# A change to a kernel

A Trainium2 kernel in raw Bass. Each change is traced through the code before it is run; then its result is given, and at the end why.

## The inputs

From the reference program:

~~~python
D_MODEL = 1024
BATCH = 1
SEQ = 256
DEPTH = 2
DEC_BATCH = 8
DEC_SEQ = 1
PAST_LEN = 1024
PAGE_SIZE = 128
PLE_DIM = 256
SSD_EXPAND = 2
SSD_D_INNER = SSD_EXPAND * D_MODEL
SSD_HEADDIM = 64
SSD_HEADS = SSD_D_INNER // SSD_HEADDIM
SSD_GROUPS = 4
SSD_HPG = SSD_HEADS // SSD_GROUPS
SSD_STATE = 128
SSD_CONV = 4
SSD_CHUNK = 128
SSD_CONV_DIM = SSD_D_INNER + 2 * SSD_GROUPS * SSD_STATE
SSD_IN_DIM = SSD_D_INNER + SSD_CONV_DIM + SSD_HEADS
NSA_HEADS = 16
NSA_KV_HEADS = 4
NSA_REP = NSA_HEADS // NSA_KV_HEADS
NSA_HEAD_DIM = D_MODEL // NSA_HEADS
NSA_BLOCK = 64
NSA_TOP_BLOCKS = 16
NSA_WINDOW = 512
NSA_QBLK = 16
NSA_KV_SLOTS = 4
NSA_IN_DIM = NSA_HEADS * NSA_HEAD_DIM + 6 * NSA_KV_HEADS * NSA_HEAD_DIM + 3 * NSA_HEADS
N_EXPERTS = 16
N_EXPERT_GROUPS = 4
EXPERTS_PER_GROUP = N_EXPERTS // N_EXPERT_GROUPS
MOE_TOP_K = 2
D_FF_EXPERT = 512
N_SSD_LAYERS = (DEPTH + 1) // 2
N_NSA_LAYERS = DEPTH // 2
DEEPNORM_ALPHA = (2.0 * DEPTH) ** 0.25
LN_EPS = 1e-5
~~~

The reference program's inputs, by name, type and shape:

~~~text
x_prompt: float32 [1, 256, 1024]
x_sample: float32 [8, 1, 1024]
state_ssm: float32 [1, 8, 32, 64, 128]
state_conv: float32 [1, 8, 3, 3072]
cache_kv: float32 [1, 80, 128, 4, 4, 64]
cache_win: float32 [1, 8, 512, 2, 4, 64]
page_table: int32 [8, 8]
p_prompt: float32 [2, 1, 256, 256]
p_sample: float32 [2, 8, 1, 256]
ssd_w_in: float32 [1, 1024, 5152]
ssd_conv_w: float32 [1, 4, 3072]
ssd_conv_b: float32 [1, 3072]
ssd_dt_bias: float32 [1, 32]
ssd_a_log: float32 [1, 32]
ssd_d: float32 [1, 32]
ssd_norm_g: float32 [1, 2048]
ssd_w_out: float32 [1, 2048, 1024]
nsa_w_in: float32 [1, 1024, 2608]
nsa_pos_w: float32 [1, 2, 64, 4]
nsa_w_out: float32 [1, 1024, 1024]
ln1_g: float32 [2, 1024]
ln1_b: float32 [2, 1024]
ln2_g: float32 [2, 1024]
ln2_b: float32 [2, 1024]
router_w: float32 [1024, 16]
router_bias: float32 [16]
moe_w_gate: float32 [2, 16, 1024, 512]
moe_w_up: float32 [2, 16, 1024, 512]
moe_w_down: float32 [2, 16, 512, 1024]
ple_proj: float32 [2, 256, 1024]
ple_gate: float32 [2, 1024, 1024]
~~~

## The kernel

This version passes the check below. Parts that the changes do not touch are left out, as marked.

~~~python
from contextlib import ExitStack
import numpy as np
import concourse.bass as bass
from concourse import mybir
F32 = mybir.dt.float32
I32 = mybir.dt.int32
ALU = mybir.AluOpType
ACT = mybir.ActivationFunctionType
AX = mybir.AxisListType
P = 128
D = 1024
KD = D // P
SEQ = 256
DB = 8
T = SEQ + DB
# ... lines 16 to 19 left out
JC = CD // P
AH, AKV, REP, BLK, WIN, PAST, PAGE = 16, 4, 4, 64, 512, 1024, 128
NPG = PAST // PAGE
NBP = PAST // BLK
QS = 64 ** -0.5
KVT = 6 * AKV * 64 // P
NE, FF, EG = 16, 512, 4
# ... lines 27 to 30 left out
class Chain:
    def __init__(self, sem):
        self.sem, self.n = sem, 0
# ... lines 34 to 37 left out
def trunk(nc, I, O):
    root = ExitStack()
    with root:
        def sem(name):
            return root.enter_context(nc.semaphore(name))
        def keep(name, shape, dt=F32):
            return root.enter_context(nc.sbuf_tensor(name, shape, dt))
        ring = keep("expert_ring", [P, 2, 3 * CH])
        ring_b, ring_c = keep("expert_ring_b", [P, 2 * KD * T]), keep("expert_ring_c", [P, CH])
        mixed = keep("gates_and_hidden", [P, NE // 2 * T + 2 * FF])
        xT = keep("xT", [P, KD, T])
        ident = keep("ident", [P, P])
        ones = keep("ones", [P, P])
        m384 = keep("m384", [P, 3 * P])
        lnp = keep("lnp", [P, 2, 4, KD])
        rw = keep("router_w", [P, KD, NE])
        rbias = keep("router_bias", [P, NE])
        epst = keep("eps", [P, 1])
# ... lines 56 to 62 left out
        dve_step, act_step, pool_step = (Chain(sem(n)) for n in ("dve_step", "act_step", "pool_step"))
# ... lines 64 to 74 left out
        proj_done, proj_taken = sem("proj_done"), sem("proj_taken")
        x_rows = [nc.dram_tensor(f"x_rows{L}", [T, D], F32, kind="Internal").ap() for L in range(2)]
        def load_unit(sp, L, n, dst, part=slice(0, CH)):
            i, r = n // 6, n % 6
            src = I[("moe_w_gate", "moe_w_up", "moe_w_down")[r // 2]][NE * L + 2 * i + r % 2] if i < NE // 2 else I["ple_gate"][2 * L + r]
# ... lines 80 to 86 left out
        ld_cmp, c_used = [sem(f"ld_cmp{n}") for n in range(3)], sem("c_used")
# ... lines 88 to 94 left out
        def cmp_multiply(eng, b, a):
            x = cmp_buffer(b)[:, :, a, :].rearrange("p n (c l) -> p n c l", l=BLK)
            return eng.tensor_tensor(x, x, wb[:, a:a + 1, :].unsqueeze(1).to_broadcast([P, NPG, 2, BLK]), ALU.mult)
# ... lines 98 to 106 stand in the diff
        over_sems = [[sem(f"over{L}_{n}") for n in ("ld", "dve", "pe", "act")] for L in range(2)]
        win_out = sem("win_out")
        ssd_sems = []
# ... lines 110 to 112 left out
        with ExitStack() as ssd:
            def sb(name, shape, dt=F32):
                return ssd.enter_context(nc.sbuf_tensor(name, shape, dt))
# ... lines 116 to 143 left out
            early = mixed[:, 0:12 * P]
# ... lines 145 to 161 left out
            pt = [ssd.enter_context(nc.psum_tensor(f"ss{i}", [P, 512], F32)) for i in range(8)]
# ... lines 163 to 169 left out
            o_done, o_taken, d0, t0 = proj_done, proj_taken, JC + 1, 2 * JC + 1
            taken = lambda m: 2 * m + 1
# ... lines 172 to 193 left out
            with nc.Block() as block:
# ... lines 195 to 298 left out
                def _(pool):
# ... lines 300 to 325 left out
                    pool.wait_ge(s_sq, 1)
                    s = zs[:, :, SEQ:T].rearrange("p (g a) t -> p g a t", a=4)
                    pool_step(pool, G.tensor_tensor(s[:, :, 0:2], s[:, :, 0:2], s[:, :, 2:4], ALU.add))
                    G.tensor_tensor(s[:, :, 0], s[:, :, 0], s[:, :, 1], ALU.add).then_inc(s_sum, 1)
                    add_squares(2)
# ... lines 331 to 336 stand in the diff
                    def silu(m):
                        act.wait_ge(conv_done, m)
                        A(cv[:, conv_at[m - 1], :], cacc[:, m % 2, :], ACT.Silu).then_inc(silu_done, 1)
                    def take_z(j):
                        act.wait_ge(z_done, j + 1)
                        A(zs[:, j, :], z_bank[:, 0:T], ACT.Copy).then_inc(z_taken, 1)
# ... lines 343 to 430 left out
                def _(pe):
                    tr, mm = nc.tensor.transpose, nc.tensor.matmul
                    tri = m384[:, 0:P]
# ... lines 434 to 508 left out
                    def y_pair(j):
# ... lines 510 to 516 left out
                        for s in range(2):
                            h, half = 2 * j + s, 64 * s
                            mm(yb[half:half + 64, P:SEQ], xd[:, 1, h * HD:(h + 1) * HD], mm_[:, h % 4, SEQ:3 * P], start=False, stop=True,
                               skip_group_check=True).then_inc(y_done, 1)
# ... lines 521 to 618 left out
                def _(dve):
# ... lines 620 to 771 left out
                    dve_step(dve, V.reciprocal(wst[:], wst[:]))
                    V.tensor_tensor(wb[:], wb[:], wst[:].unsqueeze(2).to_broadcast([P, 4, BLK]), ALU.mult)
                    for m in range(KD):
                        dve.wait_ge(o_done, d0 + m + 1)
# ... lines 776 to 837 stand in the diff
            r_log, r_sig, r_turn, r_gate, r_rank, r_slots, r_xtr, r_xtok, r_idx, r_tok, r_rows, r_got, r_over, r_evac, r_row0, r_row1 = router_sems
            gathered, packed, gu_half, gu_done, silu_ok, hid_ok, turned, ht_ok, down_done, ys_ok, sc_done, acc_ok = moe_sems
            tile3 = [(0, P), (P, P), (SEQ, DB)]
            NF, NP2 = FF // P, NE // 2
            n1, n2, n8 = NP2 * L, 2 * NP2 * L, 8 * NP2 * L
            with ExitStack() as st:
                def sb(name, shape, dt=F32):
                    return st.enter_context(nc.sbuf_tensor(f"{name}{L}", shape, dt))
                ple = sb("ple_projected", [P, KD, T])
                acc = sb("acc", [P, KD, T])
# ... lines 848 to 850 left out
                gto = sb("gates_over", [NE, T])
# ... lines 852 to 854 left out
                xg = sb("x_packed", [P, KD, 2 * CAP])
                sg = sb("silu_gate", [P, FF])
                sel, cmp5, eq5, rank, insel, gs, best = (
                    sb("sel", [P, 3, NE]), sb("cmp", [P, 3, EG, EG, EG]), sb("eq", [P, 3, EG, EG, EG]),
                    sb("rank", [P, 3, NE]), sb("insel", [P, 3, NE]), sb("gs", [P, 3, EG]), sb("best", [P, 3, EG]))
                score, wsum, slot, gover, cmax = sb("score", [P, 3, NE]), sb("wsum", [P, 3]), sb("slot", [P, 3, NE]), sb("gover", [P, 3, NE]), sb("cmax", [1, 1])
# ... lines 861 to 867 stand in the diff
                ohid = over[:, 3 * T:(3 + NF) * T].rearrange("p (f t) -> p f t", f=NF)
                rs, sgm = sgt[:, 0:2, :], sgt[:, 2:4, :]
                gb = [st.enter_context(nc.psum_tensor(f"mg{L}{n}", [P, 512], F32)) for n in range(2)]
# ... lines 871 to 887 stand in the diff
                    n = eng.value_load(most[0:1, 0:1], min_val=0, max_val=T)
                    with eng.If(n > CAP):
                        if first is not None:
                            first()
# ... lines 892 to 895 left out
                with nc.Block() as block:
                    @block.sync
                    def _(sp):
# ... lines 899 to 916 left out
                        def over_load(e):
                            sp.wait_ge(o_dve, NDV * e + 1)
                            for w, name in enumerate(("moe_w_gate", "moe_w_up", "moe_w_down")):
                                src = I[name][bass.ds(NE * L + e, 1)].rearrange("a p n -> (a p) n")
# ... lines 921 to 925 left out
                        if L == 0:
                            load_cmp(sp, 0, page)
                            sp.wait_ge(sc_done, n8 + 8 * NP2)
# ... lines 929 to 932 left out
                        if out is not None:
                            for m in range(0, KD, 2):
                                sp.wait_ge(e_out, KD * L + m + 2)
                                store(sp, out[:, m:m + 2, :], xT[:, m:m + 2, :])
                    @block.tensor
                    def _(pe):
                        tr, mm = nc.tensor.transpose, nc.tensor.matmul
# ... lines 940 to 1006 stand in the diff
                            for q, (t0, n) in enumerate(tile3):
# ... lines 1008 to 1014 stand in the diff
                                for k in range(4):
                                    last = tr(gb[a][:, k * P:(k + 1) * P], xrow[:, i % 2, (4 * a + k) * P:(4 * a + k + 1) * P], ident[:])
                                last.then_inc(gathered, 1)
# ... lines 1018 to 1056 left out
                        def down(i):
                            pe.wait_ge(ht_ok, n1 + i + 1)
                            if i >= 1:
                                pe.wait_ge(ys_ok, n2 + 2 * i)
                            for s in range(2):
                                landed(6 * i + 4 + s)
                            for a in range(2):
                                for k in range(NF):
                                    for s in range(2):
                                        o = k * D + a * 512
                                        last = mm(ob[2 + a][s * CAP:(s + 1) * CAP, :], ht[:, k, s * CAP:(s + 1) * CAP], unit(6 * i + 4 + s)[:, o:o + 512],
                                                  start=k == 0, stop=k == NF - 1)
# ... lines 1069 to 1079 stand in the diff
                                scatter(i - 1)
                            up(i)
                            if i == 0:
# ... lines 1083 to 1086 left out
                            if i < NP2 - 2:
                                slot_token(i + 2, 1, ob[1], T)
                                slot_token(i + 2, 2, ob[1], T).then_inc(r_idx, 1)
# ... lines 1090 to 1111 left out
                        for m in range(KD):
# ... lines 1113 to 1123 left out
                            if m == 0:
                                pe.wait_ge(ln_total, L + 1)
                                mm(hb[0][:, 0:T], ones[:], rs[:, 0, :], start=True, stop=True).then_inc(s_mean, 1)
                            if m == 2:
                                pe.wait_ge(ln_squares, L + 1)
                                mm(hb[1][:, 0:T], ones[:], rs[:, 1, :], start=True, stop=True).then_inc(s_var, 1)
                    @block.scalar
                    def _(act):
                        A_ = nc.scalar.activation
# ... lines 1133 to 1160 stand in the diff
                                act.wait_ge(hid_ok, n1 + i)
                            A_(sg[:], hb[0][:], ACT.Silu).then_inc(silu_ok, 1)
                            if i == 0:
# ... lines 1164 to 1168 left out
                            A_(ht[:].rearrange("p f c -> p (f c)"), ob[0][:], ACT.Copy).then_inc(ht_ok, 1)
# ... lines 1170 to 1186 left out
                        for k in range(KD):
                            act.wait_ge(s_cent, KD * ln_b.use + k + 1)
                            A_(xT[:, k, :], acc[:, k, :], ACT.Square).then_inc(s_sq, 1)
                        act.wait_ge(s_var, ln_b.use + 1)
                        A_(rs[:, 1, :], hb[1][:, 0:T], ACT.Sqrt, scale=1.0 / D, bias=epst[:, 0:1]).then_inc(s_sqrt, 1)
                        A_(sg[0:1, FF - 1:FF], epst[0:1, 0:1], ACT.Sigmoid)
                        for m in range(KD):
                            act.wait_ge(e_evac, KD * L + m + 1)
                            if m >= 2:
                                act.wait_ge(e_out, KD * L + m - 1)
                            A_(sgm[:, m % 2, :], gate_ev[:, m % 2, 0:T], ACT.Sigmoid, bias=gate_ev[:, m % 2, T:T + 1]).then_inc(e_sig, 1)
                            act.wait_ge(s_rs, KD * ln_b.use + m + 1)
# ... lines 1199 to 1211 stand in the diff
                            a = acc[:, 0, :] if k == 1 else rs[:, 0, :]
                            if k < KD - 1:
                                pool_step(pool, G.tensor_tensor(rs[:, 0, :], a, acc[:, k, :], ALU.add))
                            else:
                                G.tensor_tensor(rs[:, 0, :], a, acc[:, k, :], ALU.add).then_inc(ln_total, 1)
                        for k in range(1, KD):
                            pool.wait_ge(s_sq, KD * ln_b.use + k + 1)
                            a = xT[:, 0, :] if k == 1 else rs[:, 1, :]
                            if k < KD - 1:
# ... lines 1221 to 1251 stand in the diff
                        dve_step(dve, V.tensor_scalar(insel[:], rank[:], 1.5, None, ALU.is_lt))
                        dve_step(dve, V.tensor_tensor(rank[:], sel[:], insel[:], ALU.mult))
                        dve_step(dve, V.tensor_reduce(gs[:].rearrange("p q g -> p (q g)"), rank[:].rearrange("p q (g j) -> p (q g) j", j=EG), AX.X, ALU.add))
# ... lines 1255 to 1263 left out
                        V.tensor_tensor(i3, i3, best[:].rearrange("p q g -> p (q g)").unsqueeze(2).to_broadcast([P, 3 * EG, EG]), ALU.mult).then_inc(r_gate, 1)
                        dve.wait_ge(r_gate, 2 * L + 1)
                        dve_step(dve, V.tensor_tensor(rank[:], insel[:], score[:], ALU.mult))
                        dve_step(dve, V.tensor_reduce(wsum[:], rank[:], AX.X, ALU.add))
# ... lines 1268 to 1274 stand in the diff
                        dve_step(dve, i1)
                        def onehot(e0, e1):
                            for q0, q1, n in ((0, 2, P), (2, 3, DB)):
                                V.tensor_tensor(sel1[0:n, q0:q1, e0 * CAP:e1 * CAP].rearrange("p q (e c) -> p q e c", c=CAP),
                                                slot[0:n, q0:q1, e0:e1].unsqueeze(3).to_broadcast([n, q1 - q0, e1 - e0, CAP]),
                                                iota64[0:n, :].unsqueeze(1).unsqueeze(1).to_broadcast([n, q1 - q0, e1 - e0, CAP]), ALU.is_equal).then_inc(r_slots, 1)
                        def slot_gates(i, n, bank, at):
                            V.tensor_copy(idxi[:, i:i + n], bank[:, at:at + 17 * n].rearrange("p (i c) -> p i c", c=17)[:, :, 0]).then_inc(r_tok, 1)
                            V.tensor_copy(idxf[:, i:i + n], bank[:, at:at + 17 * n].rearrange("p (i c) -> p i c", c=17)[:, :, 0])
                            for h in range(2):
                                r = slice(64 * h, 64 * h + 64)
                                i1 = V.tensor_copy(gcol[r, i:i + n], bank[r, at + 1 + 2 * i:at + 1 + 2 * i + 19 * n].rearrange("p (i c) -> p i c", c=19)[:, :, h])
                            dve_step(dve, i1)
                        def scatter_gates(i):
                            return V.tensor_scalar(sgt[:, i, :], iotaT[:], idxf[:, i:i + 1], gcol[:, i:i + 1], ALU.is_equal, ALU.mult)
                        onehot(0, 2)
                        onehot(2, 4)
# ... lines 1292 to 1307 stand in the diff
                                dve.wait_ge(sc_done, n8 + 8 * i + d + 1)
                                if i >= 1:
                                    dve.wait_ge(acc_ok, n8 + 8 * (i - 1) + d + 1)
                                V.tensor_tensor(acc[:, d, :], acc[:, d, :], sc_bank[d % 4][:, 0:T], ALU.add).then_inc(acc_ok, 1)
                        for i in range(NP2):
                            if i >= 1:
                                add(i - 1)
                            dve.wait_ge(silu_ok, n1 + i + 1)
                            dve.wait_ge(gu_done, n2 + 2 * i + 2)
                            if i >= 1:
# ... lines 1318 to 1324 stand in the diff
                            V.memset(gox, 0.0).then_inc(o_dve, 1)
                        def over_add(e):
                            dve.wait_ge(o_dve, NDV * e + 1)
                            V.tensor_scalar(gox, gto[:], ident[0:NE, bass.ds(e, 1)], None, ALU.mult).then_inc(o_dve, 1)
                            for f in range(NF):
                                dve.wait_ge(o_act, NF * e + f + 1)
                                V.tensor_tensor(ohu, hb[1][:, 0:T], osg, ALU.mult).then_inc(o_dve, 1)
                                dve.wait_ge(o_dve, NDV * e + 3 + 2 * f)
                                V.tensor_tensor(ohid[:, f, :], gb[0][:, 0:T], ohu, ALU.mult).then_inc(o_dve, 1)
# ... lines 1334 to 1341 left out
                        V.memset(cmax[:], 0.0).then_inc(r_over, 1)
                        add(NP2 - 1)
                        dve.wait_ge(s_mean, ln_b.use + 1)
                        dve_step(dve, V.tensor_scalar(rs[:, 0, :], hb[0][:, 0:T], 1.0 / D, None, ALU.mult))
                        for k in range(KD):
                            dve.wait_ge(s_gc, KD * ln_b.use + k + 1)
                            V.tensor_tensor(acc[:, k, :], acc[:, k, :], rs[:, 0, :], ALU.subtract).then_inc(s_cent, 1)
                        if L == 0:
                            dve.wait_ge(ld_cmp[cmp_slot(0)], 16 * NPG)
                            for a in range(4):
                                i1 = cmp_multiply(V, 0, a)
# ... lines 1353 to 1359 stand in the diff
                            dve_step(dve, V.tensor_tensor(sgm[:, m % 2, :], sgm[:, m % 2, :], ple[:, m, :], ALU.mult))
                            dve.wait_ge(s_out, KD * ln_b.use + m + 1)
                            V.tensor_tensor(xT[:, m, :], sgm[:, m % 2, :], acc[:, m, :], ALU.add).then_inc(e_out, 1)
                        for m in range(KD):
# ... lines 1364 to 1368 left out
                            V.scalar_tensor_tensor(ev[:, 0:T], rs[:, 0, :], ev[:, T + 1:T + 2], ev[:, 0:T], ALU.mult, ALU.add).then_inc(e_evac, 1)
# ... lines 1370 to 1373 left out
        with ExitStack() as nsa:
            def sb(name, shape, dt=F32):
                return nsa.enter_context(nc.sbuf_tensor(name, shape, dt))
# ... lines 1377 to 1402 left out
            sc, pcn, nb, tmp = sb("s_cmp", [P, NBP]), sb("p_cmp", [P, NBP]), sb("block_bias", [P, NBP]), sb("imp_tmp", [P, NBP])
# ... lines 1404 to 1417 left out
            tile_done, tile_taken, d0, t0 = proj_done, proj_taken, JC + 1 + KD, 2 * JC + 1 + KD
            o_done, o_taken = proj_done, proj_taken
            od0, ot0 = (n + JC + 2 * KD + KVT + 2 for n in (0, JC))
# ... lines 1421 to 1428 left out
            score_done, soft_done, ex_done, wgt_ok, scaled, tr_ok, pts_ok, pv_ok, ot_ok = (
# ... lines 1430 to 1437 left out
            def load_kv(sp, j, page):
                s = KV_SLOT[j]
                for g in range(4):
                    if j < 4:
                        b, table, first = 2 * g + j % 2, "ksel_pages", 4 * (j // 2)
# ... lines 1443 to 1448 left out
                    else:
                        b, table, first = 2 * g + (j - 6) // 3, "vsel_pages", 4 * ((j - 6) % 3)
                    for q in range(4):
                        src = I[table][bass.ds(page[b * NPG + first + q], 1)].rearrange("a p c -> (a p) c")
                        sp.dma_start(kv_buf[s][:, (4 * g + q) * 256:(4 * g + q + 1) * 256], src).then_inc(ld_kv[s], 16)
            with nc.Block() as block:
# ... lines 1455 to 1511 left out
                def _(pool):
# ... lines 1513 to 1516 left out
                            cmp_multiply(nc.gpsimd, b, a).then_inc(c_mult, 1)
                    for u in range(NU):
                        pool.wait_ge(wgt_ok, u + 1)
# ... lines 1520 to 1525 stand in the diff
                    for m in range(NT):
                        c, s = m // 4, (m // 4) % 2
                        if m % 4 == 0:
                            pe.wait_ge(ld_chunk[s], n_base[s] + 16 * (c // 2 + 1))
                        if m >= 8:
                            pe.wait_ge(tile_taken, t0 + m - 7)
# ... lines 1532 to 1536 left out
                    def score(pair):
# ... lines 1538 to 1555 left out
                    def values(pair):
                        i, v = pair // 2, pair % 2
                        ob = pt[4 + i % 2]
# ... lines 1559 to 1568 left out
                        for half in range(2):
                            vw = slice(v * 256 + (2 * (i // 4) + half) * 64, v * 256 + (2 * (i // 4) + half) * 64 + 64)
                            mm(ob[64 * half:64 * half + 64, P:SEQ], vtok[:, 1, vw], pts[:, half, SEQ:3 * P], start=False, stop=v == 1,
                               skip_group_check=True).then_inc(pv_ok, 1)
# ... lines 1573 to 1740 left out
                def _(act):
                    A_ = nc.scalar.activation
# ... lines 1743 to 2006 left out
    tri = (r[:, None] <= r[None, :]).astype(np.float32)
# ... lines 2008 to 2033 left out
def kernel(x_prompt, x_sample, state_ssm, state_conv, cache_kv, cache_win, page_table, p_prompt, p_sample,
# ... lines 2035 to 2083 left out
    I = {n: nc.dram_tensor("in_" + n, a.shape, mybir.dt.from_np(a.dtype), kind="ExternalInput").ap() for n, a in ins.items()}
# ... lines 2085 to 2098 left out
~~~

## The check

Each version is built for the chip and then run in the instruction-level simulator with its race detector on. The run must end, and the outputs must be finite and agree with the reference within bounds. A version can fail by a data race, a semaphore race, a deadlock, NaN or inf, wrong values, a read of memory that it has not written, or a refusal by the build. The simulator fills memory that was never written with NaN and refuses most reads of bytes that still belong to an earlier tile.

## Change 1, to the kernel above

~~~diff
--- before.py
+++ after.py
@@ -98,9 +98,15 @@
         def cmp_sum(eng, b, a):
             x = cmp_buffer(b)[:, :, a, :].rearrange("p n (c l) -> p n c l", l=BLK)
             return eng.tensor_reduce(kcd[:, a, b, :].rearrange("p (n c) -> p n c", c=2), x, AX.X, ALU.add)
+        tile_sum = mixed[:, T:2 * T]
+        def add_tiles(pool, taken):
+            for m in range(1, KD - 1):
+                pool.wait_ge(proj_taken, taken + m + 1)
+                pool_step(pool, nc.gpsimd.tensor_tensor(tile_sum, xT[:, 0, :] if m == 1 else tile_sum, xT[:, m, :], ALU.add))
         def unit_value(L, n):
             return 16 * (L * 8 + n // 8 + 1 + (n >= 8)) if n % 8 < 2 else 16 * (L * 6 + n // 8 + 1)
         ln_sems = [sem("ln_" + n) for n in ("mean", "cent", "sq", "var", "sqrt", "norm", "scaled", "out")]
+        a_small, a_taken = sem("a_small"), sem("a_small_taken")
         ln_total, ln_squares, ln_inv = [sem("ln_" + n) for n in ("total", "squares", "inv")]
         router_sems = [sem("r_" + n) for n in ("log", "sig", "turn", "gate", "rank", "slots", "xtr", "xtok", "idx", "tok", "rows", "got", "over", "evac", "row0", "row1")]
         moe_sems = [sem("m_" + n) for n in ("gather", "packed", "gate_half", "gate_up", "silu", "hid", "turned", "ht", "down", "ys", "scatter", "acc")]
@@ -331,6 +337,7 @@
                     to_end(3)
                     gate(3)
                     add_squares(3)
+                    add_tiles(pool, t0)
                 @block.scalar
                 def _(act):
                     A = nc.scalar.activation
@@ -776,62 +783,11 @@
                         V.scalar_tensor_tensor(xT[:, m, :], xT[:, m, :], ALPHA, o_bank[m][:, 0:T], ALU.mult, ALU.add).then_inc(o_taken, 1)
         nc.clear_and_free_semaphores(ssd_sems)
         class Norm:
-            def __init__(self, L, which, src, sq, rs, pm, pv, sc):
-                self.src, self.sq, self.rs, self.pm, self.pv, self.sc = src, sq, rs, pm, pv, sc
+            def __init__(self, L, which):
                 self.use = 2 * L + which
                 self.g, self.b = lnp[:, L, 2 * which, :], lnp[:, L, 2 * which + 1, :]
-            def pe(self, pe, ready=None, between=None):
-                s_mean, s_cent, s_sq, s_var, s_sqrt, s_rs, s_gc, s_out = ln_sems
-                for k in range(KD):
-                    if ready is not None:
-                        ready(k)
-                    last = nc.tensor.matmul(self.pm[:, 0:T], ones[:], self.src[:, k, :], start=k == 0, stop=k == KD - 1)
-                last.then_inc(s_mean, 1)
-                if between is not None:
-                    between()
-                for k in range(KD):
-                    pe.wait_ge(s_sq, KD * self.use + k + 1)
-                    last = nc.tensor.matmul(self.pv[:, 0:T], ones[:], self.sq[:, k, :], start=k == 0, stop=k == KD - 1)
-                last.then_inc(s_var, 1)
-            def act(self, act, sigmoid_table, first=None, between=None):
-                s_mean, s_cent, s_sq, s_var, s_sqrt, s_rs, s_gc, s_out = ln_sems
-                for k in range(KD):
-                    act.wait_ge(s_cent, KD * self.use + k + 1)
-                    nc.scalar.activation(self.sq[:, k, :], self.src[:, k, :], ACT.Square).then_inc(s_sq, 1)
-                act.wait_ge(s_var, self.use + 1)
-                nc.scalar.activation(self.rs[:, 1, :], self.pv[:, 0:T], ACT.Sqrt, scale=1.0 / D, bias=epst[:, 0:1]).then_inc(s_sqrt, 1)
-                nc.scalar.activation(sigmoid_table, epst[0:1, 0:1], ACT.Sigmoid)
-                if first is not None:
-                    first()
-                for k in range(KD):
-                    if k == 3 and between is not None:
-                        between()
-                    act.wait_ge(s_rs, KD * self.use + k + 1)
-                    nc.scalar.activation(self.src[:, k, :], self.src[:, k, :], ACT.Identity, scale=self.g[:, k:k + 1], bias=self.b[:, k:k + 1]).then_inc(s_out, 1)
-            def dve(self, dve, between=None):
-                s_mean, s_cent, s_sq, s_var, s_sqrt, s_rs, s_gc, s_out = ln_sems
-                V = nc.vector
-                V.tensor_copy(self.sc[:, 0:KD, T:T + 1], self.b.unsqueeze(2))
-                V.memset(self.sc[:, KD, T:T + 1], 1.0)
-                dve.wait_ge(s_mean, self.use + 1)
-                dve_step(dve, V.tensor_scalar(self.rs[:, 0, :], self.pm[:, 0:T], 1.0 / D, None, ALU.mult))
-                for k in range(KD):
-                    V.tensor_tensor(self.src[:, k, :], self.src[:, k, :], self.rs[:, 0, :], ALU.subtract).then_inc(s_cent, 1)
-                for k in range(KD):
-                    dve.wait_ge(s_cent, KD * self.use + k + 1)
-                    V.tensor_scalar(self.sc[:, k, 0:T], self.src[:, k, :], self.g[:, k:k + 1], None, ALU.mult).then_inc(s_gc, 1)
-                dve.wait_ge(s_sqrt, self.use + 1)
-                dve_step(dve, V.reciprocal(self.sc[:, KD, 0:T], self.rs[:, 1, :]))
-                dve.wait_ge(s_sq, KD * self.use + KD)
-                dve.wait_ge(s_gc, KD * self.use + KD)
-                for k in range(KD):
-                    V.tensor_tensor(self.src[:, k, :], self.src[:, k, :], self.sc[:, KD, 0:T], ALU.mult).then_inc(s_rs, 1)
-                    if k == KD // 2 - 1 and between is not None:
-                        between()
             def scaled_ready(self, eng, k):
                 eng.wait_ge(ln_sems[-2], KD * self.use + k + 1)
-            def out_ready(self, eng, k):
-                eng.wait_ge(ln_sems[-1], KD * self.use + k + 1)
         CAP = 64
         def tail(L, out=None):
             ld_p, e_done, e_sig, e_out, e_proj, e_pre, e_evac = ple_sems
@@ -861,7 +817,6 @@
                 route = sb("token_and_gates", [P, 3, 1 + NE])
                 sel1 = sb("slot_onehot", [P, 3, NE * CAP])
                 idxf, idxi, gcol = sb("slot_token", [P, NP2]), sb("slot_token_int", [P, NP2], I32), sb("slot_gate", [P, NP2])
-                scT = sg[0:NE, 0:T]
                 xtok = [xrow[:, 0, :], xrow[:, 1, :], ys[:]]
                 over = xrow[:].rearrange("p a b -> p (a b)")
                 osg, ohu, gox = over[:, 0:T], over[:, T:2 * T], over[0:NE, 2 * T:3 * T]
@@ -871,17 +826,21 @@
                 hb = [st.enter_context(nc.psum_tensor(f"mh{L}{n}", [P, 512], F32)) for n in range(2)]
                 ob = [st.enter_context(nc.psum_tensor(f"mo{L}{n}", [P, 512], F32)) for n in range(4)]
                 scaled = sel1[:].rearrange("p q s -> p (q s)")[:, 0:(KD + 1) * (T + 2)].rearrange("p (k t) -> p k t", k=KD + 1)
-                log_ev = sg[0:NE, 0:T + 1]
+                log_ev = sg[:, 0:T]
                 gate_ev = xg[:].rearrange("p k c -> p (k c)")[:, 0:2 * (T + 2)].rearrange("p (a t) -> p a t", a=2)
                 gate_bank = [ob[2], ob[3], ob[0], gb[0], ob[1], gb[1]]
                 s_mean, s_cent, s_sq, s_var, s_sqrt, s_rs, s_gc, s_out = ln_sems
-                ln_a = Norm(L, 0, xT, acc, rs, gb[0], gb[1], scaled)
-                ln_b = Norm(L, 1, acc, xT, rs, hb[0], hb[1], scaled)
+                ln_a, ln_b = Norm(L, 0), Norm(L, 1)
+                ua = ln_a.use
+                early = sel1[:].rearrange("p q s -> p (q s)")
+                rwg = early[:, 0:KD * 32].rearrange("p (k e) -> p k e", k=KD)
+                fold, bias_row, rtok = early[:, 256:256 + 32], early[:, 288:288 + NE], early[:, 320:323]
+                logit = early[:, 336:336 + 3 * NE].rearrange("p (q e) -> p q e", q=3)
                 unit = lambda n: ring[:, (n % 8) // 3, ((n % 8) % 3) * CH:((n % 8) % 3 + 1) * CH] if n % 8 < 6 else (ring_b[:, 0:CH], ring_c[:])[n % 8 - 6]
                 row = [r_row0, r_row1]
-                xtr_bank = [gb[0], gb[1], ob[0], ob[1], gb[0], gb[1]]
+                xtr_bank = [gb[0], ob[0], ob[1], gb[1], gb[0], ob[0]]
                 sc_bank = [ob[0], gb[0], ob[1], gb[1]]
-                p_bank = [ob[n] for n in (0, 1, 2, 3, 2, 3, 2, 3)]
+                p_bank = [ob[2 + n % 2] for n in range(KD)]
                 o_ld, o_dve, o_pe, o_act = over_sems[L]
                 NPE, NDV = 1 + NF + KD, 1 + 2 * NF + KD
                 def overflow(eng, body, first=None, last=None):
@@ -940,67 +899,66 @@
                         def project(m):
                             if m == 0:
                                 pe.wait_ge(ld_p, 32 * L + 32)
-                            if m >= 4:
+                                pe.wait_ge(a_taken, 2 * L + 2)
+                            if m >= 2:
                                 pe.wait_ge(e_pre, KD * L + m - 1)
                             for k in range(2):
                                 last = mm(p_bank[m][:, 0:T], wple[:, k, m * P:(m + 1) * P], pT[:, k, :], start=k == 0, stop=k == 1)
                             last.then_inc(e_proj, 1)
-                        ln_a.pe(pe, between=lambda: project(0))
+                        mm(gb[0][:, 0:T], ones[:], tile_sum, start=True, stop=False)
+                        mm(gb[0][:, 0:T], ones[:], xT[:, KD - 1, :], start=False, stop=True).then_inc(s_mean, 1)
                         for k in range(KD):
-                            ln_a.scaled_ready(pe, k)
-                            last = mm(hb[0][0:NE, 0:T + 1], rw[:, k, :], scaled[:, k, 0:T + 1], start=k == 0, stop=k == KD - 1)
+                            last = mm(ob[3][:, 0:NE], ln_a.b[:, k:k + 1].to_broadcast([P, P]), rw[:, k, :], start=k == 0, stop=k == KD - 1)
+                        last.then_inc(a_small, 1)
+                        for k in range(KD):
+                            pe.wait_ge(s_sq, KD * ua + k + 1)
+                            last = mm(gb[1][:, 0:T], ones[:], acc[:, k, :], start=k == 0, stop=k == KD - 1)
+                        last.then_inc(s_var, 1)
+                        pe.wait_ge(s_gc, KD * (ua + 1))
+                        for k in range(KD):
+                            c = slice(32 * (k % 4), 32 * (k % 4) + 32)
+                            last = mm(hb[0][c, 0:T], rwg[:, k, :], xT[:, k, :], start=k < 4, stop=k >= 4, skip_group_check=True)
                         last.then_inc(r_log, 1)
+                        pe.wait_ge(s_sqrt, ua + 1)
+                        for q, (t0, n) in enumerate(tile3):
+                            last = tr(ob[2][0:n, q:q + 1], rs[0:1, 1, t0:t0 + n], ident[0:1, 0:1])
+                        last.then_inc(a_small, 1)
+                        pe.wait_ge(r_evac, L + 1)
+                        for q, (t0, n) in enumerate(tile3):
+                            last = mm(hb[1][0:n, q * NE:(q + 1) * NE], log_ev[:, t0:t0 + n], fold[:, 0:NE], start=True, stop=True)
+                        last.then_inc(r_turn, 1)
                         def turn_x(c):
                             t0, n = tile3[c // 2]
                             if c >= 4:
                                 pe.wait_ge(r_xtok, 6 * L + c - 3)
-                            elif c >= 2:
-                                pe.wait_ge(e_pre, KD * L + c - 1)
-                            ln_a.out_ready(pe, 4 * (c % 2) + 3)
                             for a in range(4):
                                 last = tr(xtr_bank[c][0:n, a * P:(a + 1) * P], xT[:, 4 * (c % 2) + a, t0:t0 + n], ident[:])
                             last.then_inc(r_xtr, 1)
-                        project(1)
-                        pe.wait_ge(r_sig, L + 1)
-                        for q, (t0, n) in enumerate(tile3):
-                            last = tr(hb[1][0:n, q * NE:(q + 1) * NE], scT[:, t0:t0 + n], ident[0:NE, 0:NE])
-                        last.then_inc(r_turn, 1)
-                        project(2)
-                        project(3)
-                        turn_x(0)
-                        turn_x(1)
-                        for c in range(2, 6):
+                        for c in range(6):
                             turn_x(c)
-                        project(4)
                         pe.wait_ge(r_gate, 2 * L + 1)
                         tri = m384[:, 0:P]
                         for q, (t0, n) in enumerate(tile3):
                             for p in range(q):
                                 mm(hb[0][0:n, q * NE:(q + 1) * NE], ones[:, 0:n], insel[:, p, :], start=p == 0, stop=False)
-                            mm(hb[0][0:n, q * NE:(q + 1) * NE], tri[0:n, 0:n], insel[0:n, q, :], start=q == 0, stop=True)
+                            last = mm(hb[0][0:n, q * NE:(q + 1) * NE], tri[0:n, 0:n], insel[0:n, q, :], start=q == 0, stop=True)
+                        last.then_inc(r_rank, 1)
                         for q, (t0, n) in enumerate(tile3):
-                            last = mm(hb[0][:, 3 * NE:4 * NE], ones[0:n, :], insel[0:n, q, :], start=q == 0, stop=q == 2)
+                            last = mm(hb[1][:, 0:NE], ones[0:n, :], insel[0:n, q, :], start=q == 0, stop=q == 2)
                         last.then_inc(r_rank, 1)
                         def slot_token(i, q, bank, at):
                             n = tile3[q][1]
                             return mm(bank[:, at:at + 1 + NE], sel1[0:n, q, i * P:(i + 1) * P], route[0:n, q, :], start=q == 0, stop=q == 2)
-                        project(5)
-                        project(6)
-                        project(7)
-                        pe.wait_ge(r_slots, 6 * L + 2)
+                        project(0)
+                        pe.wait_ge(r_gate, 2 * L + 2)
                         pe.wait_ge(r_xtok, 6 * L + 6)
-                        for a in range(2):
-                            for k in range(4):
-                                d = 4 * a + k
-                                for q, (t0, n) in enumerate(tile3):
-                                    last = mm(gb[a][:, k * P:(k + 1) * P], xtok[q][0:n, d * P:(d + 1) * P], sel1[0:n, q, 0:P], start=q == 0, stop=q == 2)
-                            last.then_inc(gathered, 1)
-                        pe.wait_ge(r_gate, 2 * L + 2)
-                        pe.wait_ge(r_slots, 6 * L + 4)
                         for i in range(2):
+                            pe.wait_ge(r_slots, 6 * L + 2 * i + 2)
                             for q in range(3):
-                                last = slot_token(i, q, ob[0], i * (1 + NE))
-                        last.then_inc(r_idx, 1)
+                                last = slot_token(i, q, ob[i], 0)
+                            last.then_inc(r_idx, 1)
+                        for m in range(1, KD):
+                            project(m)
                         def gates_over():
                             pe.wait_ge(e_pre, KD * (L + 1))
                             pe.wait_ge(r_over, 2 * L + 1)
@@ -1008,7 +966,7 @@
                                 last = tr(ob[2][0:NE, t0:t0 + n], gover[0:n, q, :], ident[0:n, 0:n])
                             last.then_inc(r_got, 1)
                         def turn_rows(i):
-                            pe.wait_ge(row[i % 2], 16 * (4 * L + i // 2 + 1 if i % 2 else 3 * L + i // 2))
+                            pe.wait_ge(row[i % 2], 16 * (4 * L + i // 2 + 1))
                             for a in range(2):
                                 if i >= 2:
                                     pe.wait_ge(acc_ok, n8 + 8 * (i - 2) + 6 + 2 * a)
@@ -1069,11 +1027,12 @@
                             last.then_inc(down_done, 1)
                         def scatter(i):
                             pe.wait_ge(ys_ok, n2 + 2 * i + 2)
-                            pe.wait_ge(r_tok, 14 * L + min(2 * i + 4, 14))
+                            pe.wait_ge(r_tok, 15 * L + min(2 * i + 5, 15))
                             for d in range(KD):
                                 if 8 * i + d >= 4:
                                     pe.wait_ge(acc_ok, n8 + 8 * i + d - 3)
                                 mm(sc_bank[d % 4][:, 0:T], ys[:, d * P:(d + 1) * P], sgt[:, i, :], start=True, stop=True).then_inc(sc_done, 1)
+                        turn_rows(0)
                         for i in range(NP2):
                             gate(i)
                             if i >= 1:
@@ -1133,28 +1092,35 @@
                         def take_projected(m):
                             act.wait_ge(e_proj, KD * L + m + 1)
                             A_(ple[:, m, :], p_bank[m][:, 0:T], ACT.Copy).then_inc(e_pre, 1)
-                        def score_sigmoid():
-                            act.wait_ge(r_evac, L + 1)
-                            A_(scT, log_ev[:, 0:T], ACT.Sigmoid, bias=log_ev[:, T:T + 1]).then_inc(r_sig, 1)
-                        ln_a.act(act, sg[0:1, FF - 1:FF], lambda: take_projected(0), score_sigmoid)
-                        for m in range(1, 4):
-                            take_projected(m)
+                        for k in range(KD):
+                            act.wait_ge(s_cent, KD * ua + k + 1)
+                            A_(acc[:, k, :], xT[:, k, :], ACT.Square, scale=1.0 / 32).then_inc(s_sq, 1)
+                        act.wait_ge(s_var, ua + 1)
+                        A_(rs[:, 1, :], gb[1][:, 0:T], ACT.Sqrt, bias=epst[:, 0:1]).then_inc(s_sqrt, 1)
+                        A_(gto[0:1, 0:1], epst[0:1, 0:1], ACT.Sigmoid)
+                        act.wait_ge(a_taken, 2 * L + 2)
+                        A_(score[:], logit, ACT.Sigmoid).then_inc(r_sig, 1)
                         for c in range(6):
                             t0, n = tile3[c // 2]
                             act.wait_ge(r_xtr, 6 * L + c + 1)
-                            A_(xtok[c // 2][0:n, (c % 2) * 512:(c % 2 + 1) * 512], xtr_bank[c][0:n, :], ACT.Copy).then_inc(r_xtok, 1)
+                            A_(xtok[c // 2][0:n, (c % 2) * 512:(c % 2 + 1) * 512], xtr_bank[c][0:n, :], ACT.Copy, scale=rtok[0:n, c // 2:c // 2 + 1]).then_inc(r_xtok, 1)
                             if c % 2 == 1:
                                 act.wait_ge(r_xtok, 6 * L + c + 1)
                                 act.dma_start(x_rows[L][t0:t0 + n, :], xtok[c // 2][0:n, :]).then_inc(r_rows, 16)
-                        for m in range(4, KD):
+                        for m in range(KD):
                             take_projected(m)
                         def pack(i):
                             for a in range(2):
                                 act.wait_ge(gathered, n2 + 2 * i + a + 1)
                                 if i >= 1:
                                     act.wait_ge(gu_done, n2 + 2 * i)
-                                A_(xg[:, 4 * a:4 * a + 4, :].rearrange("p k c -> p (k c)"), gb[a][:], ACT.Copy).then_inc(packed, 1)
+                                for k in range(4 * a, 4 * a + 4):
+                                    last = A_(xg[:, k, :], gb[a][:, (k % 4) * P:(k % 4 + 1) * P], ACT.Identity, scale=ln_a.g[:, k:k + 1], bias=ln_a.b[:, k:k + 1])
+                                last.then_inc(packed, 1)
                         pack(0)
+                        for k in range(KD):
+                            act.wait_ge(s_rs, KD * ua + k + 1)
+                            A_(xT[:, k, :], xT[:, k, :], ACT.Identity, scale=ln_a.g[:, k:k + 1], bias=ln_a.b[:, k:k + 1]).then_inc(s_out, 1)
                         for i in range(NP2):
                             act.wait_ge(gu_done, n2 + 2 * i + 1)
                             if i >= 1:
@@ -1199,13 +1165,19 @@
                             A_(acc[:, m, :], acc[:, m, :], ACT.Identity, scale=ln_b.g[:, m:m + 1], bias=ln_b.b[:, m:m + 1]).then_inc(s_out, 1)
                     @block.gpsimd
                     def _(pool):
-                        for i in range(1, NP2):
-                            pool.wait_ge(r_tok, 14 * L + (1 if i == 1 else 2 * (i - 2) + 3))
-                            if i == 1:
+                        for i in range(NP2):
+                            pool.wait_ge(r_tok, 15 * L + (i + 1 if i < 2 else 2 * i))
+                            if i == 0:
                                 pool.wait_ge(r_rows, 48 * (L + 1))
-                            pool.wait_ge(gathered, n2 + max(2, 2 * i - 2))
+                            if i >= 2:
+                                pool.wait_ge(gathered, n2 + 2 * i - 2)
                             nc.gpsimd.indirect_dma_start(xrow[:, i % 2, :], None, x_rows[L][:, :],
                                                          bass.IndirectOffsetOnAxis(idxi[:, i:i + 1], 0)).then_inc(row[i % 2], 16)
+                            if i == 1:
+                                pool.wait_ge(r_xtr, 6 * L + 6)
+                                pool.wait_ge(ln_inv, 2 * L + 1)
+                                for k in range(KD):
+                                    nc.gpsimd.tensor_tensor(xT[:, k, :], xT[:, k, :], rs[:, 1, :], ALU.mult).then_inc(s_rs, 1)
                         G = nc.gpsimd
                         for k in range(1, KD):
                             pool.wait_ge(acc_ok, n8 + 8 * (NP2 - 1) + k + 1)
@@ -1221,31 +1193,40 @@
                                 pool_step(pool, G.tensor_tensor(rs[:, 1, :], a, xT[:, k, :], ALU.add))
                             else:
                                 G.tensor_tensor(rs[:, 1, :], a, xT[:, k, :], ALU.add).then_inc(ln_squares, 1)
-                        pool.wait_ge(ln_inv, L + 1)
+                        pool.wait_ge(ln_inv, 2 * L + 2)
                         for k in range(KD):
                             G.tensor_tensor(acc[:, k, :], acc[:, k, :], scaled[:, KD, 0:T], ALU.mult).then_inc(s_rs, 1)
                     @block.vector
                     def _(dve):
                         V = nc.vector
-                        V.memset(sel[:], 0.5)
-                        V.memset(score[:], 0.5)
+                        V.memset(logit, 0.0)
                         V.tensor_copy(route[:, :, 0:1], tokid[:].unsqueeze(2))
-                        def scale_logits():
-                            dve.wait_ge(r_log, L + 1)
-                            V.tensor_tensor(log_ev, hb[0][0:NE, 0:T + 1], scaled[0:NE, KD, 0:T + 1], ALU.mult).then_inc(r_evac, 1)
-                        ln_a.dve(dve, scale_logits)
+                        dve_step(dve, V.memset(rwg, 0.0))
+                        V.tensor_tensor(rwg[:, :, 0:NE], rw[:], ln_a.g.unsqueeze(2).to_broadcast([P, KD, NE]), ALU.mult)
+                        V.tensor_reduce(fold, ident[:].rearrange("p (r e) -> p e r", e=32), AX.X, ALU.add).then_inc(s_gc, KD)
+                        dve.wait_ge(s_mean, ua + 1)
+                        dve_step(dve, V.tensor_scalar(rs[:, 0, :], gb[0][:, 0:T], 1.0 / D, None, ALU.mult))
+                        for k in range(KD):
+                            V.tensor_tensor(xT[:, k, :], xT[:, k, :], rs[:, 0, :], ALU.subtract).then_inc(s_cent, 1)
+                        dve.wait_ge(a_small, 2 * L + 1)
+                        V.tensor_copy(bias_row, ob[3][:, 0:NE]).then_inc(a_taken, 1)
+                        dve.wait_ge(r_log, L + 1)
+                        V.tensor_copy(log_ev, hb[0][:, 0:T]).then_inc(r_evac, 1)
+                        dve.wait_ge(a_small, 2 * L + 2)
+                        V.reciprocal(rtok[0:DB, 2:3], ob[2][0:DB, 2:3])
+                        dve_step(dve, V.reciprocal(rtok[:, 0:2], ob[2][:, 0:2]))
                         dve.wait_ge(r_turn, L + 1)
-                        V.tensor_tensor(sel[:, 0:2, :], hb[1][:, 0:2 * NE].rearrange("p (q e) -> p q e", q=2), rbias[:].unsqueeze(1).to_broadcast([P, 2, NE]), ALU.add)
-                        dve_step(dve, V.tensor_tensor(sel[0:DB, 2, :], hb[1][0:DB, 2 * NE:3 * NE], rbias[0:DB, :], ALU.add))
+                        for q, (t0, n) in enumerate(tile3):
+                            last = V.scalar_tensor_tensor(logit[0:n, q, :], hb[1][0:n, q * NE:(q + 1) * NE], rtok[0:n, q:q + 1], bias_row[0:n, :], ALU.mult, ALU.add)
+                        last.then_inc(a_taken, 1)
+                        dve.wait_ge(r_sig, L + 1)
+                        dve_step(dve, V.tensor_tensor(sel[:], score[:], rbias[:].unsqueeze(1).to_broadcast([P, 3, NE]), ALU.add))
                         low = lower4[:].unsqueeze(1).to_broadcast([P, 3 * EG, EG, EG])
                         c4, e4 = (t[:].rearrange("p q g j i -> p (q g) j i") for t in (cmp5, eq5))
                         s3 = sel[:].rearrange("p q (g j) -> p (q g) j", j=EG)
                         si, sj = s3.unsqueeze(2).to_broadcast([P, 3 * EG, EG, EG]), s3.unsqueeze(3).to_broadcast([P, 3 * EG, EG, EG])
                         V.tensor_tensor(c4, si, sj, ALU.is_gt)
-                        i1 = V.tensor_tensor(e4, si, sj, ALU.is_equal)
-                        V.tensor_copy(score[:, 0:2, :], hb[1][:, 0:2 * NE].rearrange("p (q e) -> p q e", q=2))
-                        V.tensor_copy(score[0:DB, 2, :], hb[1][0:DB, 2 * NE:3 * NE])
-                        dve_step(dve, i1)
+                        dve_step(dve, V.tensor_tensor(e4, si, sj, ALU.is_equal))
                         dve_step(dve, V.tensor_tensor(e4, e4, low, ALU.mult))
                         dve_step(dve, V.tensor_tensor(c4, c4, e4, ALU.add))
                         dve_step(dve, V.tensor_reduce(rank[:].rearrange("p q (g j) -> p (q g) j", j=EG), c4, AX.X, ALU.add))
@@ -1268,7 +1249,7 @@
                         dve_step(dve, V.reciprocal(wsum[:], wsum[:]))
                         gates = route[:, :, 1:1 + NE]
                         V.tensor_tensor(gates, rank[:], wsum[:].unsqueeze(2).to_broadcast([P, 3, NE]), ALU.mult).then_inc(r_gate, 1)
-                        dve.wait_ge(r_rank, L + 1)
+                        dve.wait_ge(r_rank, 2 * L + 1)
                         for q0, q1, n in ((0, 2, P), (2, 3, DB)):
                             pk = hb[0][0:n, q0 * NE:q1 * NE].rearrange("p (q e) -> p q e", e=NE)
                             i1 = V.tensor_tensor(slot[0:n, q0:q1, :], pk, insel[0:n, q0:q1, :], ALU.mult)
@@ -1292,16 +1273,20 @@
                         for q0, q1, n in ((0, 2, P), (2, 3, DB)):
                             pk = hb[0][0:n, q0 * NE:q1 * NE].rearrange("p (q e) -> p q e", e=NE)
                             i1 = V.tensor_scalar(gover[0:n, q0:q1, :], pk, CAP + 0.5, None, ALU.is_gt)
-                        dve_step(dve, V.tensor_reduce(cmax[:], hb[0][0:1, 3 * NE:4 * NE], AX.X, ALU.max))
+                        dve.wait_ge(r_rank, 2 * L + 2)
+                        dve_step(dve, V.tensor_reduce(cmax[:], hb[1][0:1, 0:NE], AX.X, ALU.max))
                         V.tensor_copy(most[:], cmax[:])
                         dve.wait_ge(r_gate, 2 * L + 2)
                         V.tensor_tensor(gover[:, 0:2, :], gover[:, 0:2, :], gates[:, 0:2, :], ALU.mult)
                         V.tensor_tensor(gover[0:DB, 2, :], gover[0:DB, 2, :], gates[0:DB, 2, :], ALU.mult).then_inc(r_over, 1)
-                        dve.wait_ge(r_idx, 7 * L + 1)
-                        slot_gates(0, 2, ob[0], 0)
+                        for i in range(2):
+                            dve.wait_ge(r_idx, 8 * L + i + 1)
+                            slot_gates(i, 1, ob[i], 0)
+                        V.reciprocal(rs[:, 1, :], rs[:, 1, :]).then_inc(ln_inv, 1)
+                        onehot(4, NE)
+                        dve.wait_ge(s_out, KD * (ua + 1))
                         scatter_gates(0)
                         scatter_gates(1).then_inc(r_tok, 1)
-                        onehot(4, NE)
                         dve_step(dve, V.tensor_scalar(acc[:], xT[:], ALPHA, None, ALU.mult))
                         def add(i):
                             for d in range(KD):
@@ -1318,7 +1303,7 @@
                                 dve.wait_ge(turned, n1 + i)
                             V.tensor_tensor(hid[:], hb[1][:], sg[:], ALU.mult).then_inc(hid_ok, 1)
                             if i < NP2 - 2:
-                                dve.wait_ge(r_idx, 7 * L + i + 2)
+                                dve.wait_ge(r_idx, 8 * L + i + 3)
                                 slot_gates(i + 2, 1, ob[1], T)
                                 scatter_gates(i + 2).then_inc(r_tok, 1)
                         def zero_row():
@@ -1353,7 +1338,7 @@
                             dve_step(dve, i1)
                         dve.wait_ge(s_sqrt, ln_b.use + 1)
                         V.reciprocal(scaled[:, KD, 0:T], rs[:, 1, :]).then_inc(ln_inv, 1)
-                        dve.wait_ge(ln_inv, L + 1)
+                        dve.wait_ge(ln_inv, 2 * L + 2)
                         dve_step(dve, V.tensor_tensor(rs[:, 0, :], rs[:, 0, :], scaled[:, KD, 0:T], ALU.mult))
                         def finish(m):
                             dve.wait_ge(e_sig, KD * L + m + 1)
@@ -1520,6 +1505,7 @@
                         s = sbuf[:, u % 6, :]
                         nc.gpsimd.tensor_scalar(s[:, 0:P], s[:, 0:P], wgt[:, u % 6, 0:1], None, ALU.mult).then_inc(scaled, 1)
                         nc.gpsimd.tensor_scalar(s[:, P:3 * P], s[:, P:3 * P], wgt[:, u % 6, 1:2], None, ALU.mult).then_inc(scaled, 1)
+                    add_tiles(pool, ot0)
                 @block.tensor
                 def _(pe):
                     tr, mm = nc.tensor.transpose, nc.tensor.matmul
~~~

### Trace

1. Hunks in order.
- `tile_sum = mixed[:, T:2 * T]`, `add_tiles` on the pool engine, and two semaphores `a_small` and `a_taken`.
- A call `add_tiles(pool, t0)` in the SSD block and, last, `add_tiles(pool, ot0)` in the NSA block.
- `Norm` loses its engine methods.
- Tail aliases: `log_ev` takes 128 partitions; `rwg`, `fold`, `bias_row`, `rtok` and `logit` lie in `sel1`; `xtr_bank` and `p_bank` are reordered.
- PE: mean by two matmuls, bias row in `ob[3]`, logits in four quadrants of `hb[0]`, std transposed into `ob[2]`, fold into `hb[1]`, counts moved to `hb[1]`, slot tokens to `ob[0]` and `ob[1]`, `turn_rows(0)` added.
- ACT: scaled Square, sigmoid into `score`, per-token scale into `xtok`, affine in `pack`, affine of `xT`.
- Pool: gather 0 added, `xT` times inverse std. DVE: the router path and new counts of `r_tok`, `r_idx`, `r_rank`, `ln_inv`.

2. `add_tiles`: m runs 1..6. At m=1 it waits `taken + 2`, so tiles 0 and 1 are written; at m=6 it waits `taken + 7`. Each add is a `pool_step`, which closes the in-place chain. The sum holds tiles 0..6; PE adds tile 7 with `start=False, stop=True`. PE reads in the next Block. Columns 264..527 lie inside `early = mixed[:, 0:12 * P]` of the SSD part; its last readers are left out, so a clash there cannot be shown.

3. Does `tile_sum` collide with `rs[:, 1, :]`, if `sgt` begins `mixed`? The Sqrt writing `rs[:, 1, :]` waits `s_var`, and PE issues that after the mean matmuls; the Trainium skill's TensorE page says matmuls complete in program order. Safe.

4. Scratch in `sel1`: `rwg` 0..255, `fold` 256..287, `bias_row` 288..303, `rtok` 320..322, `logit` 336..383.
- `onehot(0, 2)` and `onehot(2, 4)` overwrite only columns 0..255 of token tile 0. PE finished with `rwg` at `r_log`, which DVE waited for.
- `onehot(4, NE)` overwrites 256..1023. ACT must be finished with `rtok`. DVE has waited `r_idx` 8L+2, behind PE's `pe.wait_ge(r_xtok, 6 * L + 6)`, so all six scaled copies are done. `logit` is released by `r_sig`.

5. Is everything written before it is read? `logit` is memset whole, then rows 0..n are filled. `rtok[0:DB, 2:3]` is read only at rows 0..7. `rwg` is zeroed under `dve_step`, then its first 16 columns of 32 are set. `fold` carries `.then_inc(s_gc, KD)` behind that on the same strict FIFO. PE waits `KD * (ua + 1)`: 8 for L=0, 24 for L=1, provided the second norm still adds 8; the total for the first is unchanged.

6. Logit algebra. k=0..3 start quadrants 0..3 and k=4..7 add to them. The Trainium skill's PSUM page makes the zero region bank × quadrant, so start for k=1 leaves quadrant 0 alone. `fold[p, e]` is 1 where p mod 32 = e, so the fold matmul sums the four partial rows. DVE multiplies by 1/std and adds `b·rw`. Square with scale 1/32 gives x²/1024, matching the Sqrt without its scale. Values agree algebraically.

7. `a_small` and `a_taken`: PE increments once for the bias row and once for the std columns; DVE increments after copying `bias_row` and after the last logits. Two per layer, matching 2L+1 and 2L+2. ACT's wait at 2L+2 also covers the reciprocals into `rtok`.

8. Banks of `turn_x`: gb0, ob0, ob1, gb1, gb0, ob0. c=4 waits `r_xtok` ≥ 6L+1 (c=0 copied), c=5 waits 6L+2 (c=1 copied). gb1 held the variance; `s_sqrt` was waited. `project(0)` into `ob[2]` waits `a_taken`; m=2 waits `e_pre` ≥ 1, m=7 waits ≥ 6, each two behind in the same bank. Counts in `hb[1]` follow `r_gate`, after DVE read the logits there. DVE reads `hb[0]` meanwhile, another bank.

9. Counts per layer. `r_tok`: 2 from the first `slot_gates`, 1 for scatters 0 and 1, 6·2 later: 15. Gather 0 waits 1, gather 1 waits 2, gather 2 waits 4, gather 7 waits 14; `slot_gates(j)` for j ≥ 2 posts 2j. `scatter(0)` waits 5, posted after `slot_token(2)`, which PE issued in trip 0. The last scatter waits 15. `r_idx`: 2+6=8; waits run 1, 2, 3..8. `r_rank` and `ln_inv`: 2 each. Row semaphores: four gathers each, wait 16·(4L+i//2+1).

10. Could PE rewrite `ob[1]` while `slot_gates(1)` still reads it? `r_tok` is posted on its first copy, so gather 1 alone is not enough. Pair 2's tokens need `sel1` from `onehot(4, NE)`, issued after `dve_step` of `slot_gates(1)`; the wait for `r_slots` would sit in lines which are left out. Nothing printed shows it missing.

11. Gather 0 overwrites `xrow[:, 0, :]`, the source of an x_rows store. `pool.wait_ge(r_rows, 48 * (L + 1))` is three full stores, so both source and DRAM are settled. Empty slots now gather row 0 with gate 0, harmless. Rows lack g and b; `pack` applies them per feature, and 128 columns per k fill xg.

12. `xT` scaling: pool waits `r_xtr` 6L+6 (all transposes done; logits earlier on PE) and `ln_inv` 2L+1. DVE's in-place reciprocal follows `a_small` 2L+2, hence after PE's transpose of the std row. ACT waits `s_rs`, posts `s_out`; DVE waits all eight before `scatter_gates(1)` overwrites `rs[:, 1, :]` and before `acc` is formed.

13. Cycle? ACT's `pack(0)` needs `turn_rows(0)`, which needs gather 0, which needs `slot_gates(0)` and ACT's stores, both earlier. ACT's `s_rs` wait needs gather 1 and the reciprocal, both before DVE's `s_out` wait. PE's projections need only `take_projected`, ahead of `pack(0)`. No cycle appears.

14. Operands: the broadcast bias is a stationary read with step 0 along the free dimension; output starts 0/32/64/96 are allowed column tiles; pool touches SBUF only; the three-operand DVE op has one PSUM tensor. The Trainium skill does not say a compute increment of 8 is refused, which leaves a small doubt.

15. Weighing: no printed line gives a fault. The riskiest new access is the pool's in-place scaling of `xT`, closed by `pool.wait_ge(r_xtr, 6 * L + 6)`. The remaining risk sits in the unseen users of `mixed` and the unseen waits. The forecast is a pass.

Verdict before the run: it passes the check (chance of passing: 72 in 100).

### Result

The version passed the check. It also gave the right result on a Trainium2 chip.

## Why change 1 passed

A near version failed with a data race:

~~~text
RaceCondition: Single-core race (core 0)
WRITE(gates_and_hidden) without proper synchronization with prior op WRITE(gates_and_hidden) which is DVE instruction #781, but this WRITE is only synchronized with DVE instructions through #780.
Prior Instruction I-4755 : DVE Reciprocal wait:S[dve_step]>=109 out=[dt.float32@gates_and_hidden_set+264:[[3136, 128], [1, 264]]] in=[dt.float32@gates_and_hidden_set+264:[[3136, 128], [1, 264]]]  update:S[ln_inv]++1
[cut]
~~~

From that version to this one:

~~~diff
--- before.py
+++ after.py
@@ -1284,8 +1284,8 @@
                             slot_gates(i, 1, ob[i], 0)
                         V.reciprocal(rs[:, 1, :], rs[:, 1, :]).then_inc(ln_inv, 1)
+                        onehot(4, NE)
+                        dve.wait_ge(s_out, KD * (ua + 1))
                         scatter_gates(0)
                         scatter_gates(1).then_inc(r_tok, 1)
-                        onehot(4, NE)
-                        dve.wait_ge(s_out, KD * (ua + 1))
                         dve_step(dve, V.tensor_scalar(acc[:], xT[:], ALPHA, None, ALU.mult))
                         def add(i):
~~~

The easiest place to break is `sgt[:, 1, :]`, whose bytes are reused. `rs, sgm = sgt[:, 0:2, :], sgt[:, 2:4, :]` makes it the same bytes as `rs[:, 1, :]`. `V.reciprocal(rs[:, 1, :], rs[:, 1, :]).then_inc(ln_inv, 1)` leaves the inverse std there, the pool engine multiplies `xT` by it, and `scatter_gates(1)` then writes scatter gates over it.

`dve.wait_ge(s_out, KD * (ua + 1))` now stands between them. All eight `s_out` come from ACT after `s_rs`. The pool posts `s_rs` after `ln_inv`, which the reciprocal posts. So the chain puts both the reciprocal's write and the pool's eight reads before the overwrite.

The near version had that wait after the scatters. Its message gives the prior write as the Reciprocal at +264 (one T), posting `ln_inv`, DVE instruction #781. The later write was ordered only through #780, likely the `dve_step` in `slot_gates`. The later instruction is not named; by the printed lines it is `scatter_gates(1)`, the only DVE write to those bytes between the reciprocal and the `s_out` wait of that version. The pool's reads were unordered with it too (not run as a reported pair).

The rule that the message and the two orders of these lines support is that a later DVE write to the same bytes needs a wait or an explicit drain covering the earlier one; program order alone did not count in the race detector.

The trace in hindsight. The forecast was right. Step 12 decided it: "DVE waits all eight before `scatter_gates(1)` overwrites `rs[:, 1, :]`" is the order the near version lacked; it had the wait, but after the scatters. It credits that wait with guarding the overwrite without naming the reciprocal's own write as the other party.

No step's conclusion is false, but two are loosely worded. Step 4's "only columns 0..255 of token tile 0" holds for that tile; the first two `onehot` calls also write the same columns of tiles 1 and 2, which hold no scratch. Step 13's "need only `take_projected`" leaves out `project(0)`'s waits on `ld_p` and `a_taken`, which step 8 partly names and which close no cycle in the printed lines. Recounted: `r_tok` 2+1+12 = 15, `r_idx` 8, `s_gc` 8 then 24, `e_pre` 1 to 6 all hold.

Steps 2, 5 and 10 leaned on left-out lines (the last readers of `early`, the second norm's `s_gc`, the `r_slots` wait). Step 3 supposed that `sgt` begins `mixed`; the message's +264 supports it. The pass settles these doubts for the simulator, step 14's increment of 8 included; the chip gave the right result in its own run.

To carry over. When a buffer is reused on the engine that last wrote it while another engine still reads it, check that a wait standing before the overwrite is reached only after both that write and those reads; a wait placed after the overwrite protects neither.
